# A change to a kernel

A Trainium2 kernel in raw Bass. Each change is traced through the code before it is run; then its result is given, and at the end why.

## The inputs

From the reference program:

~~~python
D_MODEL = 1024
BATCH = 1
SEQ = 512
DEPTH = 1
HG_HEADS = 8
HG_DK = 128
HG_DV = D_MODEL // HG_HEADS
HG_KWIDTH = HG_HEADS * HG_DK
HG_VWIDTH = HG_HEADS * HG_DV
HG_CHUNK = 64
AT_Q_HEADS = 16
AT_KV_HEADS = 4
AT_HEAD_DIM = D_MODEL // AT_Q_HEADS
AT_GROUP = AT_Q_HEADS // AT_KV_HEADS
WINDOW = 128
AT_BLOCK = WINDOW
AT_QWIDTH = AT_Q_HEADS * AT_HEAD_DIM
AT_KVWIDTH = AT_KV_HEADS * AT_HEAD_DIM
N_EXPERTS = 32
TOP_K = 4
D_FF_EXPERT = D_MODEL
SWIGLU_LIMIT = 7.0
SWIGLU_ALPHA = 1.702
MOE_BLOCK = 128
NORM_EPS = 1e-5
IN_SIZES = (HG_KWIDTH, HG_KWIDTH, HG_KWIDTH, HG_VWIDTH, HG_VWIDTH, AT_QWIDTH, AT_KVWIDTH, AT_KVWIDTH, D_MODEL, D_MODEL)
IN_WIDTH = sum(IN_SIZES)
IN_SPLITS = tuple(int(c) for c in np.cumsum(IN_SIZES)[:-1])
kernel_name = 'hybrid_hgrn2_swa_moe_encoder_block'
_drawn_inputs = setup_inputs
def setup_inputs(seed: int = 0) -> dict:
    key = jax.random.key(seed)
    ks = jax.random.split(key, 16)
    f32 = jnp.float32
    def nrm(k, shape, scale):
        return scale * jax.random.normal(k, shape, f32)
    x = jax.random.normal(ks[0], (BATCH, SEQ, D_MODEL), f32)
    norm_mix_gain = 1.0 + nrm(ks[1], (DEPTH, D_MODEL), 0.01)
    w_in = nrm(ks[2], (DEPTH, D_MODEL, IN_WIDTH), D_MODEL ** -0.5)
    hg_lb_fwd = nrm(ks[3], (DEPTH + 1, HG_KWIDTH), 0.1)
    hg_lb_bwd = nrm(ks[4], (DEPTH + 1, HG_KWIDTH), 0.1)
    hg_norm_gain = 1.0 + nrm(ks[5], (DEPTH, HG_DV), 0.01)
    attn_sink = nrm(ks[6], (DEPTH, AT_Q_HEADS), 0.5)
    w_out = nrm(ks[7], (DEPTH, D_MODEL, D_MODEL), D_MODEL ** -0.5)
    norm_ffn_gain = 1.0 + nrm(ks[8], (DEPTH, D_MODEL), 0.01)
    w_router = nrm(ks[9], (DEPTH, D_MODEL, N_EXPERTS), D_MODEL ** -0.5)
    b_router = nrm(ks[10], (DEPTH, N_EXPERTS), 0.01)
    w_up_gate = nrm(ks[11], (DEPTH, N_EXPERTS, D_MODEL, 2 * D_FF_EXPERT), D_MODEL ** -0.5)
    b_up_gate = nrm(ks[12], (DEPTH, N_EXPERTS, 2 * D_FF_EXPERT), 0.01)
    w_down = nrm(ks[13], (DEPTH, N_EXPERTS, D_FF_EXPERT, D_MODEL), D_FF_EXPERT ** -0.5)
    b_down = nrm(ks[14], (DEPTH, N_EXPERTS, D_MODEL), 0.01)
    final_norm_gain = 1.0 + nrm(ks[15], (D_MODEL,), 0.01)
    return {'x': x, 'norm_mix_gain': norm_mix_gain, 'w_in': w_in, 'hg_lb_fwd': hg_lb_fwd,
            'hg_lb_bwd': hg_lb_bwd, 'hg_norm_gain': hg_norm_gain, 'attn_sink': attn_sink,
            'w_out': w_out, 'norm_ffn_gain': norm_ffn_gain, 'w_router': w_router,
            'b_router': b_router, 'w_up_gate': w_up_gate, 'b_up_gate': b_up_gate,
            'w_down': w_down, 'b_down': b_down, 'final_norm_gain': final_norm_gain}
def setup_inputs(seed=0):
    import zlib
    import numpy as np
    out = dict(_drawn_inputs(seed))
    spreads = {}
    factors = {'hg_lb_fwd': 3.345,
     'hg_lb_bwd': 3.364,
     'hg_norm_gain': 2.938,
     'b_up_gate': 8.0,
     'b_down': 8.0,
     'final_norm_gain': 5.719}
    for name, (base, spread) in spreads.items():
        noise = np.random.default_rng([zlib.crc32(name.encode()), seed]).standard_normal(out[name].shape)
        drawn = base * np.exp(spread * noise) if base else spread * noise
        out[name] = __import__('jax').numpy.asarray(drawn.astype(out[name].dtype))
    for name, factor in factors.items():
        out[name] = (out[name] * factor).astype(out[name].dtype)
    return out
~~~

## The kernel

This version passes the check below. Parts that the changes do not touch are left out, as marked.

~~~python
from contextlib import ExitStack
import numpy as np
import concourse.bass as bass
from concourse import mybir
F32, F32R, BF16 = mybir.dt.float32, mybir.dt.float32r, mybir.dt.bfloat16
I32, U32 = mybir.dt.int32, mybir.dt.uint32
ALU, ACT, AX = mybir.AluOpType, mybir.ActivationFunctionType, mybir.AxisListType
P = 128
T, D = 512, 1024
NT, KD = T // P, D // P
NH = 8
CH = 64
NCH = T // CH
QH, KVH, DH = 16, 4, 64
WIN = 128
# ... lines 16 to 22 stand in the diff
NBC = 1 << NBC_BITS
MAXOVER = (T * TOPK - 1) // BLK
LATE = (NE - 2, NE - 1)
LIMIT, ALPHA = 7.0, 1.702
S_LIMIT = float(ALPHA * LIMIT / (1.0 + np.exp(-ALPHA * LIMIT)))
# ... lines 28 to 36 left out
K_ID, K_TF, K_TB, K_KF, K_KB, K_REL, K_SL, K_IO, K_LT, K_ON, K_CD, K_P1, K_EPS, K_SE, K_AS, K_TH, K_END = np.cumsum(
    [0, P, P, P, T, T, 3 * P, QH, NE * NBC, P, P, NE * (NB - 1), 1, 1, NE, NT * TOPK, NB - 1]).tolist()
R_LF, R_LB, R_NG, R_FG, R_END = 0, 16, 32, 40, 48
def constants():
    c = np.zeros((P, K_END + D), np.float32)
    i, s = np.arange(P), np.arange(P)[:, None]
    c[:, K_ID:K_TF] = np.eye(P)
    same = (i[None] // CH) == (s // CH)
    c[:, K_TF:K_TB] = same & (s <= i[None])
# ... lines 46 to 63 left out
def build(nc, x, norm_mix_gain, w_in, hg_lb_fwd, hg_lb_bwd, hg_norm_gain, attn_sink, w_out,
# ... lines 65 to 72 left out
    at = [BASE]
    def sb(name, shape, dt=F32):
        size = int(np.prod(shape[1:])) * (2 if dt == BF16 else 4)
        t = nc.alloc_sbuf_tensor_at(name, shape, dt, offset=at[0])
        at[0] += -(-size // 32) * 32
        return t
    cst = sb("cst", [P, K_END])
# ... lines 80 to 130 left out
    assert at[0] <= 229368, at[0]
    at[0] = front_work
    xt = sb("xt", [P, NT, D])
    junk = sb("junk", [P, D])
    at[0] = small_top
    wraw = sb("wraw", [P, RAW, 2 * FF])
    wH = sb("wH", [P, SPLIT, 2 * FF], F32R)
    wL = sb("wL", [P, SPLIT, 2 * FF], F32R)
    assert at[0] == front_work
    mTL = sb("mTL", [P, KD, T], F32R)
# ... lines 141 to 147 stand in the diff
    ixg = sb("ixg", [P, 2], I32)
    ixs = sb("ixs", [P, 2], I32)
    ixq = sb("ixq", [P, 2], I32)
# ... lines 151 to 161 left out
    assert at[0] <= att_work
    at[0] = att_work
    mTH = sb("mTH", [P, KD, T], F32R)
    mid_top = at[0]
    at[0] = att_work
    rT = sb("rT", [P, KD, T])
    at[0] = mid_top
# ... lines 169 to 189 left out
    hot0 = sb("hot0", [P, NT, BLK])
    assert at[0] <= 229368, at[0]
    at[0] = front_work
    hot_col = sb("hot_col", [P, NT * TOPK, NE * NBC], F32R)
    at[0] = front_work
    hot_one = sb("hot_one", [P, NT * TOPK, NE], F32R)
    assert at[0] <= keep_work
    at[0] = att_work
    hot_slot = sb("hot_slot", [P, NT * TOPK, P], F32R)
    xTH = sb("xTH", [P, KD, BLK], F32R)
    xTL = sb("xTL", [P, KD, BLK], F32R)
    assert at[0] <= mid_top
    ovf = sb("ovf", [P, 4, NE * (NB - 1)])
    assert at[0] <= mid_top + KD * NE * 4
    at[0] = front_work
    ucl = sb("ucl", [P, FF]); sg = sb("sg", [P, FF]); actv = sb("actv", [P, FF])
    ysb_at = at[0]
    ysb = sb("ysb", [P, D])
    assert at[0] <= keep_work
    at[0] = ngain_at
    xg = sb("xg", [P, D])
    aTH = sb("aTH", [P, KD, BLK], F32R)
# ... lines 212 to 218 stand in the diff
    bd_at = at[0]
    bd = sb("bd", [P, D], F32R)
    assert at[0] <= att_work + NT * TOPK * P * 4
    at[0] = bd_at
    bdraw = sb("bdraw", [P, D])
    at[0] = att_work + NT * TOPK * P * 4 + 2 * KD * BLK * 4
    dg = sb("dg", [P, TOPK, P])
    assert at[0] <= mid_top
    at[0] = mid_top
    bdh = sb("bdh", [P, D], F32R)
    at[0] = mid_top
# ... lines 230 to 232 left out
    assert at[0] <= 229368, at[0]
    at[0] = ngain_at
    yH0 = sb("yH0", [P, D], F32R)
    yk3b = sb("yk3b", [P, D])
    assert at[0] <= att_work
    at[0] = front_work
    yk3a = sb("yk3a", [P, TOPK - 1, D])
    assert at[0] <= ysb_at
    at[0] = ysb_at
    yL1 = sb("yL1", [P, D], F32R)
    at[0] = mid_top
    empty_all = sb("empty_all", [P, NE * NBC])
    tabf_all = sb("tabf_all", [P, NE * NBC])
# ... lines 246 to 250 left out
    nc_psum = nc.alloc_psum_tensor("psum", [P, 8 * 512], F32)
    bank = [nc_psum[:, i * 512:(i + 1) * 512] for i in range(8)]
    def sem(name):
        return nc.alloc_semaphore(name)
    def sems(name, n):
# ... lines 256 to 261 stand in the diff
        nc.tensor.matmul(ps, lh, rh, start=start, stop=False)
        nc.tensor.matmul(ps, lh, rl, start=False, stop=False)
        return nc.tensor.matmul(ps, ll, rh, start=False, stop=stop)
# ... lines 265 to 288 left out
    b_in, b_step = sem("b_in"), sem("b_step")
    top_ready, rT_done, rT_ready, wr_in, lg_done, r_step, rexp_ready = sem("top_ready"), sem("rT_done"), sem("rT_ready"), sem("wr_in"), sem("lg_done"), sem("r_step"), sem("rexp_ready")
    hot0_ready, pos_free = sem("hot0_ready"), sem("pos_free")
    tri_wr_ready, mask_ready, pos_done, place_ready = sem("tri_wr_ready"), sem("mask_ready"), sem("pos_done"), sem("place_ready")
# ... lines 293 to 296 left out
    ix_ready, xg_in, xg_zero = sem("ix_ready"), sem("xg_in"), sem("xg_zero")
    xT_done, xTh_ready, xTl_ready = sem("xT_done"), sem("xTh_ready"), sem("xTl_ready")
    ucl_ready, sg_ready, act_ready = sem("ucl_ready"), sem("sg_ready"), sem("act_ready")
    aT_done, aTh_ready, aTl_ready = sem("aT_done"), sem("aTh_ready"), sem("aTl_ready")
    y_ready, y_out = sem("y_ready"), sem("y_out")
    zeros_out, gate_out, ixq_ready, gs_in = sem("zeros_out"), sem("gate_out"), sem("ixq_ready"), sem("gs_in")
# ... lines 303 to 320 left out
    def first(i):
        return isinstance(i, int) and i == 0
    def wait_split(eng, k, b):
        eng.wait_ge(p_lo, BODY * k + (b + 1))
    def high(act, k, b):
# ... lines 326 to 328 left out
        nc.scalar.activation(wH[:, b % SPLIT, :], raw(b), ACT.Copy).then_inc(p_hi, 1)
# ... lines 330 to 356 left out
    hu = nc_psum[:, 0:4 * 512]
    ybank = nc_psum[:, 4 * 512:6 * 512]
    with nc.Block() as block:
        @block.sync
        def _(sp):
            sp.dma_start(cst[:, K_ID:K_TF], consts[:, K_ID:K_TF]).then_inc(id_in, 16)
# ... lines 363 to 366 left out
            for j in range(NT):
                sp.dma_start(xt[:, j, :], x[0, j * P:(j + 1) * P, :]).then_inc(x_in[j], 16)
                if j == 0:
                    sp.dma_start(cst[:, K_P1:], consts[:, K_P1:K_END]).then_inc(eps_in, 16)
            def load_block(slot, col, free):
                src = w_in_t[:, :, bass.ds(col, P)] if not isinstance(col, int) else w_in_t[:, :, col:col + P]
                if free is not None:
                    sp.wait_ge(fraw_in[slot], 16)
                    sp.wait_ge(w_lo, free)
                sp.dma_start(fraw[:, slot, :, :], src).then_inc(fraw_in[slot], 16)
# ... lines 377 to 380 left out
            sp.dma_start(cst[:, K_TF:K_P1], consts[:, K_TF:K_P1]).then_inc(cst_in, 16)
# ... lines 382 to 385 left out
            with sp.Fori(1, NH) as h:
                sp.dma_start(yd[bass.ds(h * (T * TOPK // NH), T * TOPK // NH), :].rearrange("(a p) d -> p a d", p=P),
                             consts[:, K_END:].unsqueeze(1).to_broadcast([P, T * TOPK // NH // P, D])).then_inc(zeros_out, 16)
                for b in range(8):
                    col = sp.snap(h * P + block_cols[b])
                    load_block(b % 4, col, sp.to_reg(8 * h + (PRE_B + b - 3)))
            d_src0 = w_out.rearrange("(q k p) n -> q p k n", p=P, k=2)
            def load_piece(k, b, src):
                if b >= RAW:
                    wait_split(sp, k, b - RAW)
                elif not first(k):
                    wait_split(sp, k - 1, b + BODY - RAW)
                sp.dma_start(raw(b) if len(src.shape) == 2 else raw(b).rearrange("p (k n) -> p k n", k=2), src).then_inc(wraw_in[b % RAW], 16)
            def up_src(e, p):
                return w_up_gate[0][bass.ds(e, 1), p * P:(p + 1) * P, :].rearrange("o p n -> (o p) n")
            def down_src(e, q):
                return w_down[0][bass.ds(e, 1), q * 2 * P:(q + 1) * 2 * P, :].rearrange("o (k p) n -> p (o k) n", p=P)
            sp.wait_ge(w_lo, PRE_B + 8 * NH)
            for q in range(2):
                load_piece(0, q, d_src0[q])
            sp.wait_ge(proj_done, PRE_G + 8 * NH)
            for q in range(2, 4):
# ... lines 408 to 414 stand in the diff
            sp.dma_start(wr[:, :, :], w_router[0].rearrange("(k p) n -> p k n", p=P)).then_inc(wr_in, 16)
# ... lines 416 to 421 stand in the diff
            def rows_out(j):
# ... lines 423 to 428 stand in the diff
            rows_out(1)
            rows_out(2)
# ... lines 431 to 436 stand in the diff
                load_piece(0, 4 + p, up_src(0, p))
            load_piece(1, 0, up_src(1, 0))
            rows_out(3)
# ... lines 440 to 449 left out
            sp.wait_ge(y_out, 16 * LATE[0])
# ... lines 451 to 458 left out
            sp.wait_ge(p_used, used((NE - 1, 8), 4))
            sp.dma_start(yk3b[:, :], yd_t[NT - 1][:, TOPK - 1, :]).then_inc(yk_in[NT - 1], 16)
            load_rows(2, (NE, 3))
# ... lines 462 to 467 stand in the diff
                    load_piece(i + 1, q, down_src(e, q))
            run_overflow(sp, overflow, needs_code=True)
            for j in range(NT):
# ... lines 471 to 476 left out
        def _(pe):
            pe.wait_ge(id_in, 16)
            pe.wait_ge(vec_in, 64)
            nc.tensor.transpose(bank[0][:, 0:R_END], rows[:, :], cst[0:R_END, K_ID:K_ID + R_END]).then_inc(vecT_done, 1)
# ... lines 481 to 487 left out
            def project_cols(g, slot, by_tile, ready, bank_sem, bank_n):
# ... lines 489 to 524 left out
            def output(h):
# ... lines 526 to 530 left out
                for j in range(NT):
                    for qd, S, d in ((qdF, SF, 0), (qdB, SB, 1)):
                        for c in range(2):
                            n = 2 * j + c
                            tok, half = slice(n * CH, (n + 1) * CH), bank[6][c * CH:(c + 1) * CH, j * P:(j + 1) * P]
# ... lines 536 to 539 left out
            def scores(h, us):
# ... lines 541 to 543 left out
                for u in us:
# ... lines 545 to 550 left out
                    half = slice(a * DH, (a + 1) * DH)
                    nc.tensor.matmul(bank[4 + a][:, 0:len(tiles) * P], aqT[half, n * P:(n + 1) * P],
                                     kcur[half, tiles[0] * P:(tiles[-1] + 1) * P], start=True, stop=True).then_inc(s_done, 1)
# ... lines 554 to 679 left out
            def turn_rows(j):
                pe.wait_ge(h_ready, 2 * j + 2)
                for half in range(2):
                    if j:
                        pe.wait_ge(rT_ready, 2 * (j - 1) + half + 1)
# ... lines 685 to 687 left out
            def logits(j):
                pe.wait_ge(rT_ready, 2 * j + 2)
                pe.wait_ge(tri_wr_ready, 2)
# ... lines 691 to 697 left out
            def positions(j):
                pe.wait_ge(mask_ready, j + 1)
                pe.wait_ge(tri_wr_ready, 1)
# ... lines 701 to 774 left out
            def x_part(i):
                pe.wait_ge(xg_in, 16 * i)
                for b_ in range(2):
                    for k in range(4 * b_, 4 * b_ + 4):
                        last = nc.tensor.transpose(bank[6 + b_][:, (k % 4) * BLK:(k % 4 + 1) * BLK], xg[0:BLK, k * P:(k + 1) * P], ident[0:BLK, 0:BLK])
                    last.then_inc(xT_done, 1)
# ... lines 781 to 787 stand in the diff
                    pe.wait_ge(b_step, BIAS_STEPS)
# ... lines 789 to 795 stand in the diff
                for p in range(8):
                    if first(i):
                        pe.wait_ge(xTl_ready, p + 1)
                    wait_split(pe, k, b0 + p)
# ... lines 800 to 806 stand in the diff
                    if turn_last and p == 1:
                        a_part(i - 1, 2 * i + KD)
                    if isinstance(i, int) and i == NE - 1 and p == 4:
# ... lines 810 to 816 left out
            def a_part(i, x_before):
                pe.wait_ge(act_ready, i + 1)
                pe.wait_ge(xTl_ready, x_before)
                if not first(i):
                    pe.wait_ge(aTl_ready, 2 * i)
                if isinstance(i, int) and i == NE - 1:
                    pe.wait_ge(gt_step, 3)
                for b_ in range(2):
                    for k in range(4 * b_, 4 * b_ + 4):
                        last = nc.tensor.transpose(bank[6 + b_][:, (k % 4) * BLK:(k % 4 + 1) * BLK], actv[0:BLK, k * P:(k + 1) * P], ident[0:BLK, 0:BLK])
                    last.then_inc(aT_done, 1)
            def down_part(i, over=False, turn_next=False, high_=aTH, low_=aTL):
                k, b0 = down_at(i, over)
                yb = Y_BANK[i] if isinstance(i, int) and i in LATE else 4
                if isinstance(i, int) and i == LATE[1]:
# ... lines 832 to 835 left out
                for q in range(4):
                    wait_split(pe, k, b0 + q)
                    slot = (b0 + q) % SPLIT
# ... lines 839 to 854 left out
            down_part(NE - 1, high_=xTH, low_=xTL)
            def combine(c, j, start, stop):
                for n in range(2):
                    cols = slice(n * 512, (n + 1) * 512)
                    ps, rows_of = bank[TILE_BANK[j] + n], place[0:BLK, c, j * P:(j + 1) * P]
                    nc.tensor.matmul(ps, rows_of, yH[c][0:BLK, cols], start=start, stop=False)
                    last = nc.tensor.matmul(ps, rows_of, yL[c][0:BLK, cols], start=False, stop=stop)
# ... lines 862 to 867 left out
            def last_tile(ks):
                for k in ks:
                    rows_of = yk3a[:, k, :] if k < TOPK - 1 else yk3b[:, :]
                    for n in range(2):
                        nc.tensor.matmul(bank[TILE_BANK[NT - 1] + n], dg[:, k, :], rows_of[:, n * 512:(n + 1) * 512],
# ... lines 873 to 879 stand in the diff
            down_bias(0)
            down_bias(1)
            pe.wait_ge(place_set, 8 + TOPK)
# ... lines 883 to 894 left out
            def overflow(i):
# ... lines 896 to 901 left out
                pe.wait_ge(place_set, 4 * (i - LATE[0]) + (4 + TOPK))
                pe.wait_ge(yL_ready, i - LATE[0] + 1)
# ... lines 904 to 907 left out
        def _(act):
# ... lines 909 to 916 left out
            for j in range(NT):
# ... lines 918 to 920 left out
                A(stat[:, 8 + j:9 + j], stat[:, j:j + 1], ACT.Sqrt, scale=1.0 / D, bias=eps).then_inc(sd0, 1)
            def split_ws(b, slot, raw_slot, raw_n, used):
# ... lines 923 to 925 left out
                A(wsH[:, slot, :, :], fraw[:, raw_slot, :, :], ACT.Copy).then_inc(w_hi, 1)
# ... lines 927 to 978 left out
            def norm_sqrt(h):
                act.wait_ge(oms_ready, h + 1)
                A(orow[:, 4:8], orow[:, 8:12], ACT.Sqrt, scale=1.0 / P, bias=eps).then_inc(osd_ready, 1)
# ... lines 982 to 1071 left out
            for k in range(4, KD):
                merged_high(k)
            def bias_high(n):
# ... lines 1075 to 1081 stand in the diff
            def row_squares(j):
                act.wait_ge(h_ready, 2 * j + 2)
                if j >= 2:
                    act.wait_ge(x2_out[j % 2], 16)
                A(xr[:, j % 2, :], hres[:, j, :], ACT.Square, accum_out=stat[:, 16 + j:17 + j]).then_inc(sd1, 1)
            def row_sqrt(j):
                act.wait_ge(sd1, 2 * j + 1)
                A(stat[:, 24 + j:25 + j], stat[:, 16 + j:17 + j], ACT.Sqrt, scale=1.0 / D, bias=eps).then_inc(sd1, 1)
            def rows_turned(j):
                for half in range(2):
                    act.wait_ge(rT_done, 2 * j + half + 1)
                    if j == 0 and half == 0:
                        act.wait_ge(wo_done, 3)
                    A(rT[:, 4 * half:4 * half + 4, j * P:(j + 1) * P],
                      bank[half].rearrange("p (k t) -> p k t", k=4), ACT.Copy).then_inc(rT_ready, 1)
# ... lines 1097 to 1110 left out
            def gate_exps():
                act.wait_ge(top_ready, NT + 1)
                for j in range(NT):
                    A(gst[:, j, 0:4], v8[:, j, 0:4], ACT.Exp, bias=gst[:, j, 4:5], accum_out=gst[:, j, 5:6]).then_inc(rexp_ready, 1)
# ... lines 1115 to 1121 left out
            def x_high(i, last_up):
                for b_ in range(2):
# ... lines 1124 to 1126 left out
                    A(xTH[:, 4 * b_:4 * b_ + 4, :], bank[6 + b_][:, 0:4 * BLK].rearrange("p (k s) -> p k s", k=4), ACT.Copy).then_inc(xTh_ready, 1)
# ... lines 1128 to 1134 left out
            def silu(i, over=False):
# ... lines 1136 to 1138 left out
                A(sg[0:BLK, :], hu[0:BLK, 0:FF], ACT.Silu, scale=ALPHA).then_inc(sg_ready, 1)
            def y_evac(i, over=False):
                act.wait_ge(p_used, used(down_at(i, over), 4))
                if not first(i):
                    act.wait_ge(y_out, 16 * i)
                A(ysb[0:BLK, :], ybank[0:BLK, :], ACT.Copy).then_inc(y_ready, 1)
            def y_gated(i, over=False):
                c = late(i)
                act.wait_ge(p_used, used(down_at(i, over), 4))
                act.wait_ge(gs_in, 16 * (i - LATE[0] + 1))
# ... lines 1149 to 1151 left out
                A(yH[c][0:BLK, :], pair(Y_BANK.get(i, 4) if isinstance(i, int) else 4)[0:BLK, :], ACT.Copy,
                  scale=gs[0:BLK, c:c + 1]).then_inc(yH_ready, 1)
# ... lines 1154 to 1206 left out
            def overflow(i):
# ... lines 1208 to 1215 left out
                act.wait_ge(x_ready, NT * (i - LATE[0]))
# ... lines 1217 to 1219 left out
            for j in range(NT):
# ... lines 1221 to 1223 left out
                A(stat[:, 40 + j:41 + j], stat[:, 32 + j:33 + j], ACT.Sqrt, scale=1.0 / D, bias=eps).then_inc(sd2, 1)
        @block.vector
        def _(dve):
# ... lines 1227 to 1242 left out
            V.tensor_tensor(lbs[:, 5, :], lbs[:, 2, :], lbs[:, 3, :], ALU.add).then_inc(lb_step, 1)
# ... lines 1244 to 1248 left out
            for t, (m, a) in ((fa, (-0.5, 0.5)), (fb_, (0.5, 0.5)), (fn, (0.25, -0.25)), (fk, (-0.25, 0.25))):
                V.tensor_scalar(t[:, :], lbs[:, 7, :], m, a, ALU.mult, ALU.add).then_inc(lb_step, 1)
# ... lines 1251 to 1278 left out
            def states(h, d):
# ... lines 1280 to 1292 left out
                for s in range(6):
                    n, b = (2 + s, 1 + s) if d == 0 else (5 - s, 6 - s)
                    dve.wait_ge(st_ready, n0 + (s + 2))
                    V.scalar_tensor_tensor(out=S[:, n, :], in0=S[:, b, :], scalar=dc[:, b:b + 1], in1=S[:, n, :],
                                           op0=ALU.mult, op1=ALU.add).then_inc(st_ready, 1)
            def softmax_front(h, us):
                for u in us:
# ... lines 1300 to 1307 left out
                    V.scalar_tensor_tensor(out=sbuf_s[:, a, 0:w], in0=cst[:, K_REL + c0:K_REL + c0 + w],
                                           scalar=cst[:, bass.ds(2 * h + (K_SL + a), 1)], in1=bank[4 + a][:, 0:w],
                                           op0=ALU.mult, op1=ALU.add).then_inc(s_ready, 1)
# ... lines 1311 to 1322 left out
            def gate(h, d):
# ... lines 1324 to 1328 left out
                V.tensor_scalar(f[:, :], th[:, :], fa[:, col], fb_[:, col], ALU.mult, ALU.add).then_inc(f_ready, 1)
                V.tensor_scalar(k[:, :], th[:, :], fn[:, col], fk[:, col], ALU.mult, ALU.add).then_inc(k_ready, 1)
            def cumulate(h, d):
# ... lines 1332 to 1336 left out
                V.tensor_tensor_scan(th[:, ::step], cst[:, K_KF:K_KB] if d == 0 else cst[:, K_KB:K_REL][:, ::-1],
                                     f[:, ::step], 0.0, ALU.mult, ALU.add).then_inc(cum_ready, 1)
# ... lines 1339 to 1342 left out
            def token_tile(h, j):
# ... lines 1344 to 1348 left out
                V.scalar_tensor_tensor(out=G1[:, j, :], in0=tht[:, j, 0, :], scalar=1.0, in1=bank[j % 2][:, P:2 * P],
                                       op0=ALU.add, op1=ALU.mult).then_inc(ts_free, 1)
                dve.wait_ge(ts_free, 4 * h + j + 1)
                V.scalar_tensor_tensor(out=G1[:, j, :], in0=tht[:, j, 1, :], scalar=1.0, in1=G1[:, j, :],
                                       op0=ALU.add, op1=ALU.mult).then_inc(G1_step, 1)
# ... lines 1354 to 1359 left out
            def norm_stats(h):
                dve.wait_ge(osq_ready, h + 1)
                V.tensor_reduce(orow[:, 8:12], ogt[:, :, :], AX.X, ALU.add).then_inc(oms_ready, 1)
            def gated_output(h):
# ... lines 1364 to 1373 left out
                V.tensor_tensor(m, m, ogt[:, :, :], ALU.add).then_inc(mg_ready, 1)
            def sink_sum(h, part):
                if part == 0:
                    dve.wait_ge(nm_ready, 8 * h + 8)
                    V.tensor_tensor(att[:, 24:32].rearrange("p (n a) -> p n a", a=2),
                                    att[:, 8:16].rearrange("p (n a) -> p n a", a=2),
                                    sinkb[:, bass.ds(2 * h, 2)].unsqueeze(1).to_broadcast([P, NT, 2]), ALU.add).then_inc(l_step, 1)
                else:
                    dve.wait_ge(se_ready, h + 1)
                    dve.wait_ge(p_ready, 8 * h + 8)
                    V.tensor_tensor(att[:, 40:48], att[:, 32:40], att[:, 16:24], ALU.add).then_inc(l_step, 1)
                    dve.wait_ge(l_step, 3 * h + 2)
                    V.reciprocal(att[:, 48:56], att[:, 40:48]).then_inc(l_step, 1)
            def gated_attention(h):
# ... lines 1388 to 1394 left out
                V.scalar_tensor_tensor(out=attn1[:, :, :], in0=tht[:, :, 2, :], scalar=1.0, in1=attn1[:, :, :],
                                       op0=ALU.add, op1=ALU.mult).then_inc(att_step, 1)
                dve.wait_ge(att_step, 2 * h + 2)
                V.tensor_copy(merged[:, :, bass.ds(h * P, P)], attn1[:, :, :]).then_inc(ma_ready, 1)
# ... lines 1399 to 1438 left out
            def low_piece(k, b):
                dve.wait_ge(p_hi, BODY * k + (b + 1))
                V.tensor_tensor(wL[:, b % SPLIT, :], raw(b), wH[:, b % SPLIT, :].bitcast(F32),
# ... lines 1442 to 1457 left out
            merged_low(4)
            low_piece(0, 2)
            merged_low(5)
# ... lines 1461 to 1471 stand in the diff
                ins.then_inc(r_step, 1)
                step[0] += 1
                dve.wait_ge(r_step, step[0])
            def add_rows(j):
# ... lines 1476 to 1480 left out
                for n in range(2):
                    hs = hres[:, j, n * 512:(n + 1) * 512]
                    V.tensor_tensor(hs, hs, bank[2 * j + n], ALU.add).then_inc(h_ready, 1)
# ... lines 1484 to 1492 left out
            def route(j):
# ... lines 1494 to 1504 left out
                with nc.allow_low_precision(reason="a sum of zeros and at most one one"):
                    V.tensor_reduce(msk[:, j, :], oh[:, j, :, :].rearrange("p k e -> p e k"), AX.X, ALU.add).then_inc(mask_ready, 1)
# ... lines 1507 to 1553 left out
            V.scalar_tensor_tensor(out=colf[:, :].rearrange("p (j k) -> p j k", j=NT), in0=idf[:, :, 0:TOPK], scalar=float(NBC),
                                   in1=blk_[:, :].rearrange("p (j k) -> p j k", j=NT), op0=ALU.mult,
                                   op1=ALU.add).then_inc(place_ready, 1)
# ... lines 1557 to 1593 left out
            def gates_and_overflow():
# ... lines 1595 to 1602 left out
                chain(V.tensor_tensor(ovf[:, 0, :].rearrange("p (e b) -> p e b", b=NB - 1),
                                      msum[:, :].unsqueeze(2).to_broadcast([P, NE, NB - 1]),
                                      cst[:, K_TH:K_END].unsqueeze(1).to_broadcast([P, NE, NB - 1]), ALU.is_gt))
                chain(V.memset(ovf[:, 1, :], 1.0))
                chain(V.tensor_tensor_scan(ovf[:, 2, :], ovf[:, 1, :], ovf[:, 0, :], 0.0, ALU.mult, ALU.add))
                chain(V.tensor_copy(ovc[:, 0:1], ovf[:, 2, NE * (NB - 1) - 1:]))
                chain(V.scalar_tensor_tensor(out=ovf[:, 3, :], in0=ovf[:, 2, :], scalar=cst[:, K_P1:K_P1 + 1], in1=ovf[:, 0, :],
                                             op0=ALU.is_equal, op1=ALU.mult))
                chain(V.tensor_tensor(ovf[:, 1, :], ovf[:, 3, :], cst[:, K_CD:K_CD + NE * (NB - 1)], ALU.mult))
                chain(V.tensor_reduce(ovc[:, 1:2], ovf[:, 1, :], AX.X, ALU.add))
                chain(V.tensor_copy(ovi[:, 0:1], ovc[:, 1:2]))
                V.tensor_copy(regs_in[:, 0:1], ovc[:, 0:1]).then_inc(over_ready, 1)
            def x_low(i):
                for b_ in range(2):
                    dve.wait_ge(xTh_ready, 2 * i + (KD - 2 + b_ + 1))
                    V.tensor_tensor(xTL[:, 4 * b_:4 * b_ + 4, :], bank[6 + b_][:, 0:4 * BLK].rearrange("p (k s) -> p k s", k=4),
                                    xTH[:, 4 * b_:4 * b_ + 4, :].bitcast(F32), ALU.subtract).then_inc(xTl_ready, 1)
            def a_low(i, high_=aTH, low_=aTL):
                for b_ in range(2):
                    dve.wait_ge(aTh_ready, 2 * i + b_ + 1)
                    V.scalar_tensor_tensor(out=low_[:, 4 * b_:4 * b_ + 4, :],
                                           in0=bank[6 + b_][:, 0:4 * BLK].rearrange("p (k s) -> p k s", k=4), scalar=1.0 / ALPHA,
                                           in1=high_[:, 4 * b_:4 * b_ + 4, :].bitcast(F32), op0=ALU.mult,
                                           op1=ALU.subtract).then_inc(aTl_ready, 1)
            def clip_up(i, over=False):
# ... lines 1628 to 1636 stand in the diff
                V.scalar_tensor_tensor(out=actv[0:BLK, :], in0=sg[0:BLK, :], scalar=S_LIMIT, in1=ucl[0:BLK, :], op0=ALU.min,
                                       op1=ALU.mult).then_inc(act_ready, 1)
            for b in (10, 11):
# ... lines 1640 to 1679 left out
            def y_low(i):
                c = late(i)
                dve.wait_ge(yH_ready, i - LATE[0] + 1)
# ... lines 1683 to 1685 left out
            def gather_sum(j):
                dve.wait_ge(yk_in[j], 16)
                for k in range(TOPK):
                    if k:
                        dve.wait_ge(sum_step, TOPK * j + k)
                    V.scalar_tensor_tensor(out=hres[:, j, :], in0=yk(j)[:, k, :], scalar=gates[:, j, k:k + 1], in1=hres[:, j, :],
                                           op0=ALU.mult, op1=ALU.add).then_inc(sum_step, 1)
            def add_late(j, n):
# ... lines 1694 to 1696 left out
                V.tensor_tensor(hres[:, j, :], hres[:, j, :], pair(TILE_BANK[j]), ALU.add).then_inc(x_ready, 1)
# ... lines 1698 to 1706 left out
            def overflow(i, code):
# ... lines 1708 to 1720 left out
                dve.wait_ge(place_set, 4 * (i - LATE[0]) + (1 + TOPK))
                V.tensor_scalar(tokf[:, 1:2], tokf[:, 0:1], -0.5 * T, None, ALU.add).then_inc(place_set, 1)
                dve.wait_ge(place_set, 4 * (i - LATE[0]) + (2 + TOPK))
                for n in range(2):
                    V.tensor_scalar(place[:, 0, n * NE * NBC:(n + 1) * NE * NBC], cst[:, K_IO:K_LT], tokf[:, n:n + 1],
                                    cst[:, K_ON:K_ON + 1], ALU.is_equal, ALU.mult).then_inc(place_set, 1)
# ... lines 1727 to 1740 left out
        def _(gp):
            G = nc.gpsimd
            G.memset(scF[:, :, :], 0.0).then_inc(zeroed, 1)
            G.memset(scB[:, :, :], 0.0).then_inc(zeroed, 1)
            gp.wait_ge(bc_in, 32)
            G.tensor_scalar(nsink[:, :], sinkb[:, :], -1.0, None, ALU.mult).then_inc(nsink_ready, 1)
# ... lines 1747 to 1752 left out
            def decayed(h, d):
# ... lines 1754 to 1758 left out
                G.tensor_tensor(qd[:, :], qp[:, :], qd[:, :], ALU.mult).then_inc(qk_ready, 1)
                G.tensor_tensor(ki[:, :], k[:, :], ki[:, :], ALU.mult).then_inc(qk_ready, 1)
            def kv_of(h):
# ... lines 1762 to 1764 left out
                src = kdup[:, kv, :] if isinstance(h, int) else kdup[:, bass.ds(kv, 1), :].rearrange("p o t -> p (o t)")
                G.tensor_copy(kcur[:, :], src).then_inc(kcur_ready, 1)
                if not first(h):
                    gp.wait_ge(att_done, 4 * h)
                G.tensor_copy(vcur[:, :, :], av[:, :, bass.ds(kv * DH, DH)]).then_inc(vcur_ready, 1)
            def head(h, is_first, is_last):
                decayed(h, 0)
                decayed(h, 1)
                for j in range(NT):
                    gp.wait_ge(G1_step, 4 * h + j + 1)
                    G.tensor_tensor(G1[:, j, :], G1[:, j, :], gainq[:, :], ALU.mult).then_inc(G1_ready, 1)
# ... lines 1776 to 1780 left out
                G.tensor_tensor(ss[:, :, :], scF[:, :, :], scB[:, :, :], ALU.add).then_inc(ss_ready, 1)
# ... lines 1782 to 1785 left out
            gp.wait_ge(mg_ready, NH)
            G.tensor_copy(tri[:, :, :], cst[:, K_LT:K_CD].rearrange("p (a s) -> p a s", a=2)).then_inc(tri_wr_ready, 1)
# ... lines 1788 to 1793 stand in the diff
            gp.wait_ge(xg_zero, 1)
            gp.wait_ge(tab_ready, 2)
            gp.wait_ge(x2_out[0], 32)
            gp.wait_ge(x2_out[1], 32)
            last_token, last_assignment = gp.to_reg(T - 1), gp.to_reg(TOPK * T - 1)
            def gather(i, code):
                gp.wait_ge(xT_done, 2 * i)
                src = tab[:, code, :] if isinstance(code, int) else tab[:, bass.ds(code, 1), :].rearrange("p o c -> p (o c)")
                G.tensor_copy(ixg[:, :], src).then_inc(ix_ready, 1)
                n = i if isinstance(i, int) else gp.to_reg(i)
                gp.wait_ge(x2_out[0], 32)
                gp.wait_ge(ix_ready, n)
                gp.indirect_dma_start(xg[0:BLK, :], None, x2d, bass.IndirectOffsetOnAxis(ap=ixg[0:BLK, 0:1], axis=0),
                                      bounds_check=last_token, oob_is_err=False).then_inc(xg_in, 16)
            def scatter(i, code):
                src = tab[:, code, :] if isinstance(code, int) else tab[:, bass.ds(code, 1), :].rearrange("p o c -> p (o c)")
                n, last = (i + 1, 16 * i) if isinstance(i, int) else (gp.to_reg(i + 1), gp.to_reg(16 * i))
                gp.wait_ge(tab_ready, 2)
                gp.wait_ge(y_ready, n)
                if not first(i):
                    gp.wait_ge(y_out, last)
                G.tensor_copy(ixs[:, :], src).then_inc(ixs_ready, 1)
                gp.wait_ge(tab_ready, 2)
# ... lines 1817 to 1829 stand in the diff
                dyn = not isinstance(i, int)
                src = tab[:, bass.ds(code, 1), :].rearrange("p o c -> p (o c)") if dyn else tab[:, code, :]
                landed, first_, combined = [gp.to_reg(v) if dyn else v for v in (16 * m, m + 1, NT * (m - 1))]
# ... lines 1833 to 1835 left out
                if dyn:
                    gp.wait_ge(gs_in, landed)
                    gp.wait_ge(comb_done, combined)
                G.tensor_copy(ixq[:, :], src).then_inc(ixq_ready, 1)
                gp.wait_ge(gate_out, 16)
                gp.wait_ge(ixq_ready, first_)
                gp.indirect_dma_start(gs[0:BLK, c:c + 1], None, gate_of, bass.IndirectOffsetOnAxis(ap=ixq[0:BLK, 1:2], axis=0),
                                      bounds_check=last_assignment, oob_is_err=False).then_inc(gs_in, 16)
                if dyn:
                    return
                G.tensor_scalar(tokf[:, 0:1], ixq[:, 0:1], 1.0, None, ALU.mult).then_inc(place_set, 1)
                gp.wait_ge(place_set, 4 * m + 1)
                G.tensor_scalar(tokf[:, 1:2], tokf[:, 0:1], -0.5 * T, None, ALU.add).then_inc(place_set, 1)
                gp.wait_ge(place_set, 4 * m + 2)
                for n in range(2):
                    G.tensor_scalar(place[:, c, n * NE * NBC:(n + 1) * NE * NBC], cst[:, K_IO:K_LT], tokf[:, n:n + 1],
                                    cst[:, K_ON:K_ON + 1], ALU.is_equal, ALU.mult).then_inc(place_set, 1)
                gp.wait_ge(place_set, 4 * m + 4)
                gp.wait_ge(gs_in, 16 * m + 16)
            for i in LATE:
                late_block(i, NBC * i)
            gp.wait_ge(over_ready, 1)
            for k in range(TOPK):
                G.tensor_scalar(dg[:, k, :], ident, gates[:, NT - 1, k:k + 1], cst[:, K_ON:K_ON + 1], ALU.mult,
                                ALU.mult).then_inc(place_set, 1)
            gp.wait_ge(y_out, 16 * LATE[0])
            def overflow(i, code):
# ... lines 1863 to 1868 stand in the diff
                G.memset(ixq[:, :], 0).then_inc(xg_zero, 1)
                gp.wait_ge(xg_zero, 3)
            run_overflow(gp, overflow, needs_code=True, ahead=all_blocks)
_INS = ['x', 'norm_mix_gain', 'w_in', 'hg_lb_fwd', 'hg_lb_bwd', 'hg_norm_gain', 'attn_sink', 'w_out',
        'norm_ffn_gain', 'w_router', 'b_router', 'w_up_gate', 'b_up_gate', 'w_down', 'b_down', 'final_norm_gain']
# ... lines 1874 to 1885 left out
~~~

## The check

Each version is built for the chip and then run in the instruction-level simulator with its race detector on. The run must end, and the outputs must be finite and agree with the reference within bounds. A version can fail by a data race, a semaphore race, a deadlock, NaN or inf, wrong values, a read of memory that it has not written, or a refusal by the build. The simulator fills memory that was never written with NaN and refuses most reads of bytes that still belong to an earlier tile.

## Change 1, to the kernel above

~~~diff
--- before.py
+++ after.py
@@ -16,7 +16,7 @@
 NE, TOPK, FF = 32, 4, 1024
 RAW, SPLIT = 6, 4
 BODY = 12
-BIAS_STEPS = 6
+BIAS_STEPS = 5
 BLK = 96
 NB = -(-T // BLK)
 NBC_BITS = (NB - 1).bit_length()
@@ -141,7 +141,8 @@
     assert at[0] <= keep_work
     at[0] = keep_work
     hres = sb("hres", [P, NT, D])
-    bias = sb("bias", [3 * NE, 2 * FF], BF16)
+    bias = sb("bias", [3 * NE, FF], BF16)
+    brow = sb("brow", [P, FF // 2])
     gd3 = sb("gd3", [P, NT, 3 * NE])
     tab = sb("tab", [P, NE * NBC, 2], I32)
     sel = sb("sel", [3 * NE, P], BF16)
@@ -212,7 +213,7 @@
     aTL = sb("aTL", [P, KD, BLK], F32R)
     assert at[0] <= att_work
     at[0] = small_top + 4 * 2 * FF * 4
-    braw = sb("braw", [3 * NE, 2 * FF])
+    braw = sb("braw", [3 * NE, FF])
     assert at[0] <= small_top + RAW * 2 * FF * 4
     at[0] = att_work
     place = sb("place", [P, 2, T], F32R)
@@ -256,6 +257,8 @@
         return [sem(f"{name}{i}") for i in range(n)]
     ident = cst[:, K_ID:K_TF]
     eps = cst[:, K_EPS:K_EPS + 1]
+    assert K_TF + FF <= K_SL
+    bias_u = cst[:, K_TF:K_TF + FF]
     gain_ffn = [vecs[:, R_FG + k:R_FG + k + 1] for k in range(KD)]
     gain_mix = [vecs[:, R_NG + k:R_NG + k + 1] for k in range(KD)]
     def mm3(ps, lh, ll, rh, rl, start, stop):
@@ -408,7 +411,7 @@
                 load_piece(0, q, d_src0[q])
             sp.wait_ge(p_lo, 2)
             for r in range(3):
-                sp.dma_start(braw[r * NE:(r + 1) * NE, :], b_up_gate[0]).then_inc(b_in, 16)
+                sp.dma_start(braw[r * NE:(r + 1) * NE, :], b_up_gate[0, :, 0:FF]).then_inc(b_in, 16)
             sp.wait_ge(mg_ready, NH)
             for j in range(NT):
                 sp.dma_start(hres[:, j, :], x[0, j * P:(j + 1) * P, :]).then_inc(h_in, 16)
@@ -416,6 +419,12 @@
             sp.dma_start(brb[:, :], b_router.to_broadcast([P, NE])).then_inc(wr_in, 16)
             sp.dma_start(ngain[:, :], norm_ffn_gain.to_broadcast([P, D])).then_inc(wr_in, 16)
             sp.dma_start(fgain[:, :], final_norm_gain.rearrange("(a n) -> a n", a=1).to_broadcast([P, D])).then_inc(wr_in, 16)
+            def load_bias_row(i, e):
+                if not first(i):
+                    sp.wait_ge(b_step, BIAS_STEPS + 2 * i)
+                for n in range(2):
+                    cols = slice(FF + n * FF // 2, FF + (n + 1) * FF // 2)
+                    sp.dma_start(brow[32 * n:32 * n + 1, :], b_up_gate[0][bass.ds(e, 1), cols]).then_inc(b_in, 16)
             sp.wait_ge(mT_done, KD)
             for p in (0, 1, 4, 5):
                 load_piece(0, 4 + p, up_src(0, p))
@@ -423,6 +432,7 @@
                 sp.wait_ge(xr_ready, j + 1)
                 sp.dma_start(x2d[j * P:(j + 1) * P, :], xr[:, j % 2, :]).then_inc(x2_out[j % 2], 16)
             sp.wait_ge(b_step, BIAS_STEPS)
+            load_bias_row(0, 0)
             for p in (2, 3):
                 load_piece(0, 4 + p, up_src(0, p))
             rows_out(0)
@@ -431,6 +441,7 @@
             def load_body(e, begun=0):
                 for p in range(begun, 8):
                     load_piece(e, p, up_src(e, p))
+                load_bias_row(e, e)
                 for q in range(4):
                     load_piece(e, 8 + q, down_src(e - 1, q))
             for p in range(6, 8):
@@ -462,6 +473,7 @@
             def overflow(i, code):
                 e = nc.s_assert_within(code >> NBC_BITS, 0, NE - 1, skip_runtime_bounds_check_because="codes are below NE * NBC")
                 sp.wait_ge(x_ready, NT)
+                load_bias_row(i, e)
                 for p in range(8):
                     load_piece(i, 4 + p, up_src(e, p))
                 for q in range(4):
@@ -781,7 +793,7 @@
             def up_part(i, over=False, turn_last=False):
                 k, b0 = up_at(i, over)
                 if not first(i):
-                    pe.wait_ge(ucl_ready, i)
+                    pe.wait_ge(ucl_ready, 2 * i - 1)
                     pe.wait_ge(sg_ready, i)
                 pe.wait_ge(sel_ready, i + 1)
                 if first(i):
@@ -789,7 +801,7 @@
                     pe.wait_ge(rT_ready, 2 * NT)
                     pe.wait_ge(top_ready, NT)
                     pe.wait_ge(pos_free, 1)
-                for n in range(4):
+                for n in range(2):
                     nc.tensor.matmul(bank[n][0:BLK, :], sel[:, 0:BLK], bias[:, n * 512:(n + 1) * 512], start=True, stop=False)
                 if not first(i):
                     pe.wait_ge(xTl_ready, 2 * i + KD)
@@ -800,7 +812,7 @@
                     slot = (b0 + p) % SPLIT
                     for n in range(4):
                         cols = slice(n * 512, (n + 1) * 512)
-                        last = mm3(bank[n][0:BLK, :], xTH[:, p, :], xTL[:, p, :], wH[:, slot, cols], wL[:, slot, cols], False, p == 7)
+                        last = mm3(bank[n][0:BLK, :], xTH[:, p, :], xTL[:, p, :], wH[:, slot, cols], wL[:, slot, cols], n >= 2 and p == 0, p == 7)
                     last.then_inc(p_used, 1)
                     if first(i) and p == 2:
                         table()
@@ -873,7 +885,7 @@
                                          start=k == 0, stop=False)
             pe.wait_ge(place_set, 8)
             pe.wait_ge(yL_ready, 1)
-            pe.wait_ge(ucl_ready, NE)
+            pe.wait_ge(ucl_ready, 2 * NE - 1)
             combine(0, 0, True, False)
             combine(0, 1, True, False)
             pe.wait_ge(bd_step, 4)
@@ -1075,7 +1087,8 @@
                 left = (3 - n) * NE
                 if n == 0:
                     act.wait_ge(b_in, 16 * 3)
-                act.wait_ge(b_step, 2 * n + 1)
+                else:
+                    act.wait_ge(b_step, 2 * n)
                 A(bias[0:left, :], braw[0:left, :], ACT.Copy).then_inc(b_step, 1)
             for n in range(3):
                 bias_high(n)
@@ -1461,11 +1474,9 @@
             merged_low(6)
             low_piece(0, 3)
             merged_low(7)
-            dve.wait_ge(b_in, 16 * 3)
-            V.tensor_scalar(braw[:, FF:2 * FF], braw[:, FF:2 * FF], 1.0, None, ALU.add).then_inc(b_step, 1)
             for n in range(2):
                 left = (2 - n) * NE
-                dve.wait_ge(b_step, 2 * n + 2)
+                dve.wait_ge(b_step, 2 * n + 1)
                 V.tensor_tensor(braw[0:left, :], braw[0:left, :], bias[0:left, :], ALU.subtract).then_inc(b_step, 1)
             step = [0]
             def chain(ins):
@@ -1628,9 +1639,13 @@
                 dve.wait_ge(p_used, used(up_at(i, over), 8))
                 if not first(i):
                     dve.wait_ge(act_ready, i)
-                V.tensor_scalar(ucl[0:BLK, :], hu[0:BLK, FF:2 * FF], 1.0 + LIMIT, 1.0 - LIMIT, ALU.min, ALU.max).then_inc(ucl_ready, 1)
+                dve.wait_ge(b_step, BIAS_STEPS + 2 * i + 2)
+                V.scalar_tensor_tensor(out=ucl[0:BLK, :], in0=hu[0:BLK, FF:2 * FF], scalar=1.0, in1=bias_u[0:BLK, :], op0=ALU.add,
+                                       op1=ALU.add).then_inc(ucl_ready, 1)
+                dve.wait_ge(ucl_ready, 2 * i + 1)
+                V.tensor_scalar(ucl[0:BLK, :], ucl[0:BLK, :], 1.0 + LIMIT, 1.0 - LIMIT, ALU.min, ALU.max).then_inc(ucl_ready, 1)
             def swiglu(i):
-                dve.wait_ge(ucl_ready, i + 1)
+                dve.wait_ge(ucl_ready, 2 * i + 2)
                 dve.wait_ge(sg_ready, i + 1)
                 if not first(i):
                     dve.wait_ge(aT_done, 2 * i)
@@ -1788,6 +1803,20 @@
             gp.wait_ge(wr_in, 64)
             G.tensor_tensor(wr[:, :, :], wr[:, :, :], vecs[:, R_FG:R_FG + KD].unsqueeze(2).to_broadcast([P, KD, NE]),
                             ALU.mult).then_inc(tri_wr_ready, 1)
+            def spread_bias(i):
+                counts = (16 * 3 + 32 * (i + 1), 2 * i - 1, BIAS_STEPS + 2 * i + 1, BIAS_STEPS + 2 * i + 2)
+                rows_in, added, half, whole = counts if isinstance(i, int) else [gp.to_reg(n) for n in counts]
+                gp.wait_ge(tri_wr_ready, 2)
+                gp.wait_ge(b_step, BIAS_STEPS)
+                gp.wait_ge(b_in, rows_in)
+                if not first(i):
+                    gp.wait_ge(ucl_ready, added)
+                for n in range(2):
+                    G.partition_broadcast(bias_u[0:BLK, n * (FF // 2):(n + 1) * (FF // 2)], brow[32 * n:32 * n + 1, :],
+                                          BLK).then_inc(b_step, 1)
+                    gp.wait_ge(tri_wr_ready, 2)
+                    gp.wait_ge(b_step, (half, whole)[n])
+            spread_bias(0)
             gp.wait_ge(xr_ready, NT)
             G.memset(xg[:, :], 0.0).then_inc(xg_zero, 1)
             G.memset(gs[:, :], 0.0).then_inc(xg_zero, 1)
@@ -1817,13 +1846,18 @@
                 gp.wait_ge(ixs_ready, i + 1)
                 gp.indirect_dma_start(yd, bass.IndirectOffsetOnAxis(ap=ixs[0:BLK, 1:2], axis=0), ysb[0:BLK, :], None,
                                       bounds_check=last_assignment, oob_is_err=False).then_inc(y_out, 16)
-            for i in range(1, 4):
-                gather(i, NBC * i)
+            gather(1, NBC)
+            gather(2, NBC * 2)
+            spread_bias(1)
+            gather(3, NBC * 3)
+            spread_bias(2)
             gp.wait_ge(zeros_out, 16 * NH)
             scatter(0, 0)
             with gp.Fori(2, NE - 2) as i:
                 gather(i + 2, NBC * (i + 2))
+                spread_bias(i + 1)
                 scatter(i - 1, NBC * (i - 1))
+            spread_bias(NE - 1)
             scatter(LATE[0] - 1, NBC * (LATE[0] - 1))
             def late_block(i, code):
                 c, m = late(i), i - LATE[0]
@@ -1863,6 +1897,7 @@
                 code = gp.snap(code)
                 gp.wait_ge(comb_done, NT * (i - (NE - 1)))
                 gather(i, code)
+                spread_bias(i)
                 late_block(i, code)
             def all_blocks():
                 gp.wait_ge(tab_ready, 4)
~~~

### Trace

1. Hunks in order.
 - `BIAS_STEPS` goes 6 to 5.
 - `bias` shrinks to [96, FF] BF16 and `brow` [P, 512] F32 is new.
 - `braw` halves.
 - `bias_u` is a view of `cst[:, K_TF:K_TF+FF]`.
 - SP loads only the gate half into `braw`, and `load_bias_row` puts two half rows on `brow` partitions 0 and 32 (`b_in`). It is called for block 0, in `load_body` and in `overflow`.
 - PE: the bias matmul covers banks 0 and 1 only, banks 2 and 3 start at p == 0, and the `ucl_ready` counts change.
 - ACT and DVE: the split chain on `b_step` is renumbered and the +1 on `braw` is gone.
 - DVE: `clip_up` becomes two instructions, and `swiglu` waits 2i+2.
 - Pool: `spread_bias` is new, called at 0, 1, 2, in the loop, at NE-1 and in overflow.

2. Space. Old `bias` took 2048*2 = 4096 bytes per partition. New `bias` takes 1024*2 = 2048 and `brow` takes 512*4 = 2048, so the sum is 4096 and everything behind stays in place. `braw` only shrinks.

3. Do the `b_step` waits chain? ACT n=0 waits `b_in` 48 and gives 1. DVE n=0 waits 2*0+1 = 1 and gives 2. ACT n=1 waits 2 and gives 3. DVE n=1 waits 3 and gives 4. ACT n=2 waits 4 and gives 5, which equals `BIAS_STEPS`. The removed DVE wait on `b_in` is covered, since its first subtract follows ACT's first copy, which waited 48. Row loads are issued only after `sp.wait_ge(b_step, BIAS_STEPS)`, so they cannot help fill the 48.

4. Which bytes of `cst` are overwritten? K_TF=128, K_TB=256, K_KF=384, K_KB=896, K_REL=1408, K_SL=1792. The view is columns 128 to 1152: the two TF/TB blocks, KF and 256 columns of KB. KF and KB feed `cumulate`. Pool reaches `spread_bias(0)` after `gp.wait_ge(mg_ready, NH)`, which is given by the last head's `gated_output`, and after `b_step` 5, whose ACT steps come after `merged_high`. Could a later reader exist? The printed later reads are K_IO, K_ON, K_TH, K_CD, K_P1, `eps` and `ident`, all outside 128 to 1152. The TF/TB readers are in left-out lines, but they belong to the heads. Identity is columns 0 to 127 and stays whole.

5. Who writes `brow`, and is it ordered with older tenants? Its bytes are the old second half of `bias`. SP writes it after `mg_ready` NH, `mT_done` KD and `b_step` 5, later than the point where ACT formerly wrote the same bytes. The only rows read, 0 and 32, are the rows written.

6. `b_in` counts. Block 0: 48+32 = 80, and Pool waits 16*3+32*1 = 80. Block 1: 112. Block 31: 48+1024 = 1072. The Trainium skill's DMA page warns that two in-flight DMAs on one semaphore make intermediate counts ambiguous. Here the wait is for the full total of both, and the next pair waits `BIAS_STEPS + 2*i`, meaning both broadcasts of block i-1 are done. No partial count is used, and `brow` is not overwritten early.

7. `bias_u` cycle. `spread_bias(i)` gives 5+2i+1 and 5+2i+2. Block 0 gives 6 and 7, block 15 gives 36 and 37, block 31 gives 68 and 69. `clip_up(i)` waits 5+2i+2, the second value. Before overwriting, Pool waits `ucl_ready` 2i-1, the first clip instruction of block i-1, the only reader of `bias_u`. Write after read and read after write are both closed. The broadcast crosses Q7 cores, but its source was landed by DMA and its consumer waits on the completion increment.

8. `clip_up` operands: `hu` is PSUM and `bias_u` is SBUF, so one tensor input comes from PSUM, output fp32 SBUF. Arithmetic: (u + 1.0) + b, then min 8, max -6, equal to the earlier +1 in `braw`. The in-place clip waits `ucl_ready` 2i+1. `swiglu` waits 2i+2. The first write of `ucl` keeps `act_ready` i.

9. PSUM. Banks 0 and 1 start on the `sel` matmul. In banks 2 and 3, `n >= 2 and p == 0` reaches `mm3`'s first matmul only, so it clears the bits and overwrites; the other two add. The groups lie in separate banks. Does the next block overwrite `hu` too soon? PE waits 2i-1: block 1 waits 1, block 31 waits 61, each the PSUM-reading instruction. The second clip instruction reads SBUF only. `combine` waits 2*NE-1 = 63, the last block's PSUM read.

10. Could Pool's new waits close a cycle? `spread_bias(0)` needs 80 on `b_in`; SP issues those before `rows_out(0)`, with no Pool step between. `spread_bias(1)` needs clip 0 and the row load after up pieces of block 1. `spread_bias(2)` needs SP past piece (2,7), which waits the split of (2,1), whose slot was used by (1,9), down(0) q1. PE can do down(0) without `scatter(0)`. Middle trip i=15: `spread_bias(16)` needs down(14) q1. That needs evacuation of block 13, which waits `y_out` 16*13, scatters 0 to 12, while Pool has issued 0 to 13. It also needs clip 15, after up(15), fed by an earlier gather.

11. Last trips. At i=29 Pool spreads 30 and scatters 28. `spread_bias(31)` then needs clip 30 and down(29) q1, which needs y 28 evacuated on `y_out` 448, scatters 0 to 27, already issued. `scatter(29)` follows it. One danger: `sp.wait_ge(y_out, 16 * LATE[0])` wants `scatter(29)`. If SP met it before the row load of block 31, that would lock. The `load_body` calls are in left-out lines before it, so the printed code shows no such order.

12. Overflow. Block NE: SP waits 5+64 = 69, given by block 31. Pool gathers, spreads and then runs `late_block`; DVE's clip waits 71. The new counts go through `gp.to_reg`, as elsewhere.

13. Does the early load of pieces hit `braw`? It sits in raw slot 4's bytes; the mapping `raw(b)` is left out. The new layout only narrows it, and the `b_step` wait before pieces 6 and 7 still means the last reader is done, at 5.

14. Is the broadcast itself legal? Pool touches SBUF only, fp32 to fp32, 96 partitions out. A source on partition 32 is not 0; the Trainium skill does not say anything against it, and that remains a builder risk.

15. Weighing: every count agrees at first, middle and last trips. The riskiest new access is Pool's overwrite of `bias_u` while DVE may read it, closed by `gp.wait_ge(ucl_ready, added)` with 2i-1. The remaining doubts are the broadcast from partition 32 and the left-out SP order near the end. The forecast is a pass.

Verdict before the run: it passes the check (chance of passing: 81 in 100).

### Result

The version failed with a data race.

~~~text
RaceCondition: Serialization hazard (Pool instruction with Q7 core 2 reading SBUF partitions 32-47 then Pool instruction with Q7 core 0 reading SBUF partitions 32-47): the earlier instruction completes at semaphore $219 >= 32 and engine Pool has only waited for $219 >= 16 when the current instruction issues; two Q7 cores both reading, or both writing, the same 16 SBUF partitions at the same time can corrupt data and hang the Pool engine (seen on trn2 hardware). Make the Pool engine wait for the earlier instruction's completion before it issues the current one.
Earlier instruction:
I-6184 :  PL DMACopy wait:S[ix_ready]>=2 out=[dt.float32@xg_163_set:[[1024, 96], [1, 1024]]] in=[dt.float32@x2d_set:[[1024, 512], [1, 1024]], dt.int32@ixg_117_set:[[2, 96], [1, 1]], R[Pool_val_511_6171]] queue=qPoolDynamic mode=Copy oob_is_err=False cce_op=AluOpType.bypass single_packet=False ant_dge_precooked=False  update:S[xg_in]+=16
Current instruction:
I-6192 :  PL PartitionBroadcast wait:S[b_step]>=8 out=[dt.float32@cst_49_set+640:[[2535, 96], [1, 512]]] in=[dt.float32@brow_113_set+16384:[[512, 1], [1, 512]]] isa_opcode=240 verify=True op_name=PartitionBroadcast _channels=96  update:S[b_step]++1
~~~

## Trying a fix

The current instruction is the `n == 1` broadcast of `spread_bias(1)`: it waits `b_step` 5+2+1 = 8 and reads `brow[32:33]`. Cores are counted from the operand's start partition, so core 0 reads partitions 32-47. The earlier instruction is the DMA of `gather(2, NBC * 2)` (`ix_ready` 2), whose `ixg[0:BLK]` indices core 2 reads there; it finishes at `xg_in` 32, while Pool is known past 16 only. The call after that gather sets it off. The repair here makes Pool wait for every issued gather. Scatters read `ixs` likewise: in trip i, `scatter(i - 2)` ends at `y_out` 16(i-1), unawaited before the broadcast. Moving both halves to partition 0 would need `brow` twice as wide, so each call passes its issued counts.

~~~diff
--- before.py
+++ after.py
@@ -1804,5 +1804,9 @@
             G.tensor_tensor(wr[:, :, :], wr[:, :, :], vecs[:, R_FG:R_FG + KD].unsqueeze(2).to_broadcast([P, KD, NE]),
                             ALU.mult).then_inc(tri_wr_ready, 1)
-            def spread_bias(i):
+            def spread_bias(i, gathered=0, scattered=0):
+                if not first(gathered):
+                    gp.wait_ge(xg_in, 16 * gathered)
+                if not first(scattered):
+                    gp.wait_ge(y_out, 16 * scattered)
                 counts = (16 * 3 + 32 * (i + 1), 2 * i - 1, BIAS_STEPS + 2 * i + 1, BIAS_STEPS + 2 * i + 2)
                 rows_in, added, half, whole = counts if isinstance(i, int) else [gp.to_reg(n) for n in counts]
@@ -1849,14 +1853,14 @@
             gather(1, NBC)
             gather(2, NBC * 2)
-            spread_bias(1)
+            spread_bias(1, 2)
             gather(3, NBC * 3)
-            spread_bias(2)
+            spread_bias(2, 3)
             gp.wait_ge(zeros_out, 16 * NH)
             scatter(0, 0)
             with gp.Fori(2, NE - 2) as i:
                 gather(i + 2, NBC * (i + 2))
-                spread_bias(i + 1)
+                spread_bias(i + 1, i + 2, i - 1)
                 scatter(i - 1, NBC * (i - 1))
-            spread_bias(NE - 1)
+            spread_bias(NE - 1, NE - 1, LATE[0] - 1)
             scatter(LATE[0] - 1, NBC * (LATE[0] - 1))
             def late_block(i, code):
@@ -1898,5 +1902,5 @@
                 gp.wait_ge(comb_done, NT * (i - (NE - 1)))
                 gather(i, code)
-                spread_bias(i)
+                spread_bias(i, i, LATE[0])
                 late_block(i, code)
             def all_blocks():
~~~

Each wait names only DMAs that Pool has already issued: `xg_in` 32 and 48, then 16(i+2) and `y_out` 16(i-1) in the loop, 496 and 464 for the last block, 16i and 480 in overflow. None can add a cycle, and the partition-32 read starts with no index read pending. No bytes move. The risks are runtime wait values needing Pool registers, and a left-out Pool instruction or a value fault that the first race hid. Chance of passing: 80 in 100.

The patched version passed the check.

The run confirms the `xg_in` and `y_out` waits together: the race is gone and the outputs agree; a chip was not tried. The patch cures the fault and keeps the whole change. It gives up overlap of the broadcasts with gathers and scatters already issued, and the `n == 0` half, read from partition 0, did not need it. No run tested the `y_out` waits alone. In overflow, the previous trip's `ixq` gather is ordered likely through `comb_done`.

## Why change 1 failed

The rule is the message's: two Pool cores must not both read, or both write, one group of 16 partitions at once, whichever tensors lie there. The skill page on GPSIMD adds that consecutive Pool instructions are no barrier between cores. Before the change, the printed Pool compute operands all started at partition 0, so one core served each group. The hazard is real on trn2, so a chip is exposed to corruption or a hang (not run).

The trace in hindsight. Step 14 quoted the right oddity, "A source on partition 32 is not 0", but asked only whether the builder allows it. Step 7 went wrong beside it: "its source was landed by DMA and its consumer waits on the completion increment" covers the data dependencies of the broadcast alone. It left out earlier Pool instructions still in flight on other tensors.

The added lines showed what to ask: `gather(2, NBC * 2)` stands before `spread_bias(1)`, and `spread_bias` had no wait on `xg_in` or `y_out`. Step 10 walked these Pool calls for deadlock only.

Steps 2, 3, 6, 8 and 9 hold. Their counts stand in the patched version, as does the `ucl_ready` wait that step 15 named. But step 15 ranked the wrong access as the riskiest: the one that failed was the Pool read of `brow[32:33]`, which it left as a doubt about the build.

To carry over. When a Pool instruction gains an operand that starts at a nonzero partition, map its cores from that start and check that Pool has waited for the completion of every earlier Pool instruction, indirect DMAs included, in which a different core reads, or writes, the same 16 partitions as this one does. Check the later Pool instructions against it in the same way; here the `b_step` wait that closes `spread_bias` holds them back.
